# A change to a kernel

A Trainium2 kernel in Tile for eight cores. Each change is traced through the code before it is run; then its result is given, and at the end why.

## The reference

~~~python
import math
import jax, jax.numpy as jnp
from jax import lax
import numpy as np
D_MODEL = 1024
BATCH = 1
SEQ = 1024
DEPTH = 1
GRID_W = 64
N_HEADS_A = 8
HEAD_DIM = 64
W_ATTN = N_HEADS_A * HEAD_DIM
WIN_H = 8
WIN_W = 16
N_BLOCKS_B = 8
BLOCK_W = 64
W_LRU = N_BLOCKS_B * BLOCK_W
CONV_W = 4
C_LRU = 8.0
SPLITS = (W_ATTN, W_ATTN, W_ATTN, W_ATTN, W_LRU, W_LRU, D_MODEL, D_MODEL)
D_IN = sum(SPLITS)
ALPHA = (2 * DEPTH) ** 0.25
BETA = (8 * DEPTH) ** -0.25
LN_EPS = 1e-5
kernel_name = "hybrid_natten_rglru_deepnorm_encoder"
def layer_norm(x, g, b):
    xf = x.astype(jnp.float32)
    mu = jnp.mean(xf, axis=-1, keepdims=True)
    var = jnp.mean(jnp.square(xf - mu), axis=-1, keepdims=True)
    y = (xf - mu) * lax.rsqrt(var + LN_EPS)
    return (y * g.astype(jnp.float32) + b.astype(jnp.float32)).astype(x.dtype)
def neighbourhood_attention(q, k, v, rpb):
    B, S, H, Dh = q.shape
    rows = S // GRID_W
    kh = min(WIN_H, rows)
    r = jnp.arange(rows)
    c = jnp.arange(GRID_W)
    rs = jnp.clip(r - kh // 2, 0, rows - kh)
    cs = jnp.clip(c - WIN_W // 2, 0, GRID_W - WIN_W)
    key_r = rs[:, None] + jnp.arange(kh)[None, :]
    key_c = cs[:, None] + jnp.arange(WIN_W)[None, :]
    dr = key_r - r[:, None] + (WIN_H - 1)
    dc = key_c - c[:, None] + (WIN_W - 1)
    n_keys = kh * WIN_W
    scale = Dh ** -0.5
    q_rows = (q * scale).reshape(B, rows, GRID_W, H, Dh).transpose(1, 0, 2, 3, 4)
    def row_fn(args):
        q_row, kr, drr = args
        idx = (kr[None, :, None] * GRID_W + key_c[:, None, :]).reshape(GRID_W, n_keys)
        k_g = k[:, idx]
        v_g = v[:, idx]
        bias = rpb[:, drr[:, None, None], dc[None, :, :]]
        bias = bias.transpose(0, 2, 1, 3).reshape(H, GRID_W, n_keys).astype(jnp.float32)
        s = jnp.einsum('bqhd,bqnhd->bhqn', q_row, k_g).astype(jnp.float32) + bias[None]
        p = jax.nn.softmax(s, axis=-1).astype(v.dtype)
        return jnp.einsum('bhqn,bqnhd->bqhd', p, v_g)
    o = lax.map(row_fn, (q_rows, key_r, dr))
    return o.transpose(1, 0, 2, 3, 4).reshape(B, S, H * Dh)
def centred_depthwise_conv(u, w, b):
    S = u.shape[1]
    left = CONV_W // 2
    up = jnp.pad(u, ((0, 0), (left, CONV_W - 1 - left), (0, 0)))
    out = sum(up[:, j:j + S] * w[j] for j in range(CONV_W))
    return out + b
def _lin_combine(e1, e2):
    a1, b1 = e1
    a2, b2 = e2
    return a1 * a2, a2 * b1 + b2
def rg_lru(x, w_gate, b_gate, lam, reverse):
    B, S, W = x.shape
    xb = x.reshape(B, S, N_BLOCKS_B, BLOCK_W)
    g = jnp.einsum('bsnd,gnde->gbsne', xb, w_gate) + b_gate[:, None, None]
    g = jax.nn.sigmoid(g.astype(jnp.float32)).reshape(2, B, S, W)
    r_gate, i_gate = g[0], g[1]
    log_a = -C_LRU * jax.nn.softplus(-lam.astype(jnp.float32)) * r_gate
    a = jnp.exp(log_a)
    mult = jnp.sqrt(-jnp.expm1(2.0 * log_a))
    first = S - 1 if reverse else 0
    pos = jnp.arange(S)[None, :, None]
    mult = jnp.where(pos == first, 1.0, mult)
    bx = mult * i_gate * x.astype(jnp.float32)
    _, h = lax.associative_scan(_lin_combine, (a, bx), axis=1, reverse=reverse)
    return h.astype(x.dtype)
def hybrid_layer(x, w_in, rpb, conv_w, conv_b, gate_w, gate_b, lam, w_ba, w_bb, b_merge, w_out, ln_g, ln_b):
    B, S, D = x.shape
    proj = x @ w_in
    offs = list(np.cumsum(SPLITS)[:-1])
    q, k, v, z_a, u, z_b, g_a, g_b = jnp.split(proj, offs, axis=-1)
    hs = (B, S, N_HEADS_A, HEAD_DIM)
    attn = neighbourhood_attention(q.reshape(hs), k.reshape(hs), v.reshape(hs), rpb)
    y_a = attn * jax.nn.silu(z_a)
    u = centred_depthwise_conv(u, conv_w, conv_b)
    h = rg_lru(u, gate_w[0], gate_b[0], lam[0], False) + rg_lru(u, gate_w[1], gate_b[1], lam[1], True)
    y_b = h * jax.nn.silu(z_b)
    m = jax.nn.sigmoid(g_a + b_merge[0]) * (y_a @ w_ba) + jax.nn.sigmoid(g_b + b_merge[1]) * (y_b @ w_bb)
    out = m @ w_out
    return layer_norm(ALPHA * x + out, ln_g, ln_b)
def setup_float32(seed: int = 0) -> dict:
    key = jax.random.key(0)
    ks = jax.random.split(key, 16)
    f32 = jnp.float32
    D = D_MODEL
    x = jax.random.normal(ks[0], (BATCH, SEQ, D), f32)
    emb_ln_g = 1.0 + 0.01 * jax.random.normal(ks[1], (D,), f32)
    emb_ln_b = 0.01 * jax.random.normal(ks[2], (D,), f32)
    w_in = jax.random.normal(ks[3], (DEPTH, D, D_IN), f32) * D ** -0.5
    rpb = 0.1 * jax.random.normal(ks[4], (DEPTH, N_HEADS_A, 2 * WIN_H - 1, 2 * WIN_W - 1), f32)
    conv_w = jax.random.normal(ks[5], (DEPTH, CONV_W, W_LRU), f32) * CONV_W ** -0.5
    conv_b = 0.01 * jax.random.normal(ks[6], (DEPTH, W_LRU), f32)
    lru_gate_w = jax.random.normal(ks[7], (DEPTH, 2, 2, N_BLOCKS_B, BLOCK_W, BLOCK_W), f32) * BLOCK_W ** -0.5
    lru_gate_b = 0.01 * jax.random.normal(ks[8], (DEPTH, 2, 2, N_BLOCKS_B, BLOCK_W), f32)
    a_c = jax.random.uniform(ks[9], (DEPTH, 2, W_LRU), f32, 0.9, 0.999)
    a_base = a_c ** (1.0 / C_LRU)
    lru_lambda = jnp.log(a_base) - jnp.log1p(-a_base)
    w_branch_attn = jax.random.normal(ks[10], (DEPTH, W_ATTN, D), f32) * (W_ATTN ** -0.5) * BETA
    w_branch_lru = jax.random.normal(ks[11], (DEPTH, W_LRU, D), f32) * (W_LRU ** -0.5) * BETA
    b_merge = 0.01 * jax.random.normal(ks[12], (DEPTH, 2, D), f32)
    w_out = jax.random.normal(ks[13], (DEPTH, D, D), f32) * (D ** -0.5) * BETA
    ln_g = 1.0 + 0.01 * jax.random.normal(ks[14], (DEPTH, D), f32)
    ln_b = 0.01 * jax.random.normal(ks[15], (DEPTH, D), f32)
    return {"x": x, "emb_ln_g": emb_ln_g, "emb_ln_b": emb_ln_b, "w_in": w_in, "rpb": rpb,
            "conv_w": conv_w, "conv_b": conv_b, "lru_gate_w": lru_gate_w, "lru_gate_b": lru_gate_b,
            "lru_lambda": lru_lambda, "w_branch_attn": w_branch_attn, "w_branch_lru": w_branch_lru,
            "b_merge": b_merge, "w_out": w_out, "ln_g": ln_g, "ln_b": ln_b}
def reference_float32(x, emb_ln_g, emb_ln_b, w_in, rpb, conv_w, conv_b, lru_gate_w, lru_gate_b, lru_lambda,
              w_branch_attn, w_branch_lru, b_merge, w_out, ln_g, ln_b):
    h = layer_norm(x, emb_ln_g, emb_ln_b)
    for l in range(DEPTH):
        h = hybrid_layer(h, w_in[l], rpb[l], conv_w[l], conv_b[l], lru_gate_w[l], lru_gate_b[l],
                         lru_lambda[l], w_branch_attn[l], w_branch_lru[l], b_merge[l], w_out[l],
                         ln_g[l], ln_b[l])
    return h
_drawn_inputs = setup_float32
def setup_float32(seed=0):
    import zlib
    import numpy as np
    out = dict(_drawn_inputs(seed))
    spreads = {}
    factors = {'emb_ln_g': 5.257,
     'emb_ln_b': 4.091,
     'rpb': 8.0,
     'conv_b': 5.943,
     'lru_gate_b': 64.0,
     'w_branch_attn': 3.997,
     'b_merge': 35.963,
     'ln_g': 33.115,
     'ln_b': 32.956}
    for name, (base, spread) in spreads.items():
        noise = np.random.default_rng([zlib.crc32(name.encode()), seed]).standard_normal(out[name].shape)
        drawn = base * np.exp(spread * noise) if base else spread * noise
        out[name] = __import__('jax').numpy.asarray(drawn.astype(out[name].dtype))
    for name, factor in factors.items():
        out[name] = (out[name] * factor).astype(out[name].dtype)
    return out
def setup_inputs():
    return {k: jnp.asarray(v).astype(jnp.bfloat16) for k, v in setup_float32(0).items()}
def reference(**inputs):
    out = reference_float32(**{k: v.astype(jnp.float32) for k, v in inputs.items()})
    return jax.tree.map(lambda v: v.astype(jnp.bfloat16), out)
~~~

## The kernel

This version passes the check below.

~~~python
import contextlib
import math
import ml_dtypes
import numpy as np
import concourse.bass as bass
import concourse.tile as tile
from concourse import mybir
from concourse.replica_groups import get_cc_xor_peer_info
F32 = mybir.dt.float32
BF = mybir.dt.bfloat16
ACT = mybir.ActivationFunctionType
OP = mybir.AluOpType
AX = mybir.AxisListType
ALPHA = 2.0 ** 0.25
EPS = 1e-5
BIG = -(2.0 ** 20)
S8 = ("core_a", "core_b", "hbm")
GROUPS = [list(range(8))]
def input_shard_spec():
    return {
        "x": (None, S8, None),
        "rpb": (None, S8, None, None),
        "conv_w": (None, None, S8),
        "conv_b": (None, S8),
        "lru_gate_w": (None, None, None, S8, None, None),
        "lru_gate_b": (None, None, None, S8, None),
        "lru_lambda": (None, None, S8),
    }
def _mask_tables():
    rows, cols = 16, 64
    rs = np.clip(np.arange(rows) - 4, 0, 8)
    cs = np.clip(np.arange(cols) - 8, 0, 48)
    q = np.zeros((64, rows, cols), np.float32)
    k = np.zeros((64, rows, cols), np.float32)
    for a in range(9):
        q[a] = (rs == a)[:, None]
        kr = np.arange(rows)
        k[a] = np.where((kr >= a) & (kr < a + 8), 0.0, BIG)[:, None]
    for a in range(49):
        q[9 + a] = (cs == a)[None, :]
        kc = np.arange(cols)
        k[9 + a] = np.where((kc >= a) & (kc < a + 16), 0.0, BIG)[None, :]
    q = q.reshape(64, 2, 8, 4, 16)[:, :, ::-1, :, ::-1].transpose(0, 1, 3, 2, 4)
    return np.ascontiguousarray(q.reshape(64, 1024)).astype(ml_dtypes.bfloat16), k.reshape(64, 1024).astype(ml_dtypes.bfloat16)
def _route(arm, r, xor):
    p = get_cc_xor_peer_info(arm.logical, xor)
    return r ^ xor, p.peer_pid, p.peer_routing_id, p.peer_dma_mask
def _split_masks(routes, counts=None):
    counts = counts or [2] * len(routes)
    far = [i for i, t in enumerate(routes) if t[3] != 0xFFFF]
    near = [i for i, t in enumerate(routes) if t[3] == 0xFFFF]
    used = 0
    masks = [0] * len(routes)
    for i in far + near:
        n = 0
        for e in range(16):
            if n < counts[i] and (routes[i][3] >> e) & 1 and not (used >> e) & 1:
                masks[i] |= 1 << e
                used |= 1 << e
                n += 1
        assert n == counts[i]
    return masks
def _ap(t, offset, dims):
    return bass.AP(t, offset, dims)
def kernel(tc, ins, outs):
    nc = tc.nc
    out = outs[0]
    x = ins["x"]
    w_in = ins["w_in"]
    ET = mybir.EngineType
    def hd(a):
        return a.tensor if isinstance(a, bass.AP) else a
    qm_np, km_np = _mask_tables()
    bf = ml_dtypes.bfloat16
    ident_d = nc.inline_tensor(np.eye(128).astype(bf), name="ident_c")
    qm_d = nc.inline_tensor(qm_np, name="qmask_c")
    km_d = nc.inline_tensor(km_np, name="kmask_c")
    pid = {}
    with contextlib.ExitStack() as es:
        cp = es.enter_context(tc.sbuf_pool(name="const", bufs=1))
        wk = es.enter_context(tc.sbuf_pool(name="work", bufs=2))
        wk4 = es.enter_context(tc.sbuf_pool(name="work4", bufs=4))
        pm = es.enter_context(tc.psum_pool(name="pmm", bufs=4))
        pt = es.enter_context(tc.psum_pool(name="ptr", bufs=3))
        pv = es.enter_context(tc.psum_pool(name="ppv", bufs=1))
        dp = es.enter_context(tc.tile_pool(name="dram", bufs=1, space=bass.MemoryType.DRAM))
        es.enter_context(tc.manual_schedule(engines={ET.PE, ET.Activation, ET.SP, ET.DVE, ET.Pool}))
        def T(name, shape, dt=BF):
            return cp.tile(shape, dt, name=name)
        wr = T("wr", [128, 3, 8, 128])
        BASES = [2560, 2048, 512, 1024, 0, 1536]
        ident2 = T("ident2", [128, 128])
        ident = ident2[:, :]
        vecs = T("vecs", [32, 128])
        def wslice(j):
            nc.sync.dma_start(wr[:, j // 2, :, 64 * (j % 2):64 * (j % 2) + 64], w_in[0].rearrange("(k p) c -> p k c", p=128)[:, :, bass.ds(pid["sp"] * 64 + BASES[j], 64)])
        xo = T("xo", [128, 1024])
        PAD = 160
        rpad = dp.tile([1, PAD * 2 + 465], BF, name="rpad")
        rph = ins["rpb"][0, 0].rearrange("a b -> (a b)").unsqueeze(0)
        rt = rpad[:, :]
        hT = [T(f"hT{kk}", [128, 8, 2, 128]) for kk in range(4)]
        hx = es.enter_context(contextlib.ExitStack())
        cc = hx.enter_context(tc.collective(replica_groups=GROUPS, shared_outs=[h[:] for h in hT], sems=8))
        for c, q in ((0, nc.sync), (1, nc.scalar)):
            q.dma_start(xo[:, c * 512:(c + 1) * 512], x[0, :, c * 512:(c + 1) * 512])
        nc.scalar.dma_start(ident2[:], ident_d[:, :])
        nc.sync.dma_start(vecs[0:8, :], ins["emb_ln_g"][:].rearrange("(k p) -> k p", p=128))
        nc.gpsimd.dma_start(vecs[8:16, :], ins["emb_ln_b"][:].rearrange("(k p) -> k p", p=128))
        nc.gpsimd.dma_start(vecs[16:32, :], ins["b_merge"][0].rearrange("t (k p) -> (t k) p", p=128))
        pid["sp"] = nc.sync.partition_id()
        for j in range(4):
            wslice(j)
        gb = T("gb", [128, 2])
        cw = T("cw", [128, 4])
        lam = T("lam", [128, 1])
        cb = T("cb", [128, 1])
        nc.sync.dma_start(rpad[:, PAD:PAD + 465], rph)
        nc.sync.dma_start(_ap(rt.tensor, rt.offset + 0, [[PAD + 465, 2], [1, PAD]]), _ap(rph.tensor, rph.offset, [[0, 2], [1, PAD]]))
        for d in range(2):
            nc.sync.dma_start(cw[64 * d:64 * d + 64], _ap(hd(ins["conv_w"]), 0, [[1, 64], [64, 4]]), allow_slow_non_contiguous=True)
        nc.sync.dma_start(lam[:], ins["lru_lambda"][0].rearrange("a c -> (a c)").unsqueeze(1))
        nc.sync.dma_start(cb[:], _ap(hd(ins["conv_b"]), 0, [[0, 2], [1, 64], [1, 1]]), allow_slow_non_contiguous=True)
        for d in range(2):
            nc.sync.dma_start(gb[64 * d:64 * d + 64], _ap(hd(ins["lru_gate_b"]), 128 * d, [[1, 64], [64, 2]]), allow_slow_non_contiguous=True)
        warm = T("warm", [128, 512])
        nc.vector.memset(warm[:], 0.0)
        epsc = T("epsc", [128, 4], F32)
        for c, val in enumerate((EPS, EPS / (ALPHA * ALPHA), 1e-30, math.log(0.125 / ALPHA))):
            nc.vector.memset(epsc[:, c:c + 1], val)
        u2 = T("u2", [128, 1027])
        nc.gpsimd.memset(u2[:, 0:2], 0.0)
        nc.gpsimd.memset(u2[:, 1024:1027], 0.0)
        gw = T("gw", [128, 2, 128])
        nc.gpsimd.memset(gw[:], 0.0)
        nc.scalar.preload_act_table_set("natural_log_exp_and_others")
        qT = T("qT", [128, 1024])
        kT = T("kT", [128, 1024])
        def warmup(n):
            ps = pm.tile([128, 512], F32, name="mm")
            for _ in range(n):
                nc.tensor.matmul(ps[:], warm[:, 0:128], warm[:], start=True, stop=True)
        warmup(10)
        vT = T("vT", [128, 32], F32)
        hb = T("hb", [128, 16], F32)
        def vec_prep():
            vps = pm.tile([128, 32], BF, name="mm")
            nc.tensor.transpose(vps[:], vecs[:], ident[0:32, 0:32])
            nc.vector.tensor_copy(vT[:], vps[:])
            nc.vector.tensor_scalar(hb[:], vps[:, 16:32], 0.5, None, OP.mult)
        mvs = T("mvs", [128, 2], F32)
        rstd = T("rstd", [128, 1], F32)
        st1 = T("st1", [128, 2, 6], F32)
        ho = T("ho", [128, 8, 128])
        dn = T("dn", [128, 4, 128])
        ones = T("ones", [128, 128])
        nc.vector.memset(ones[:], 1.0)
        HS = [slice(0, 512), slice(512, 1024)]
        def own_stats():
            for c in range(2):
                nc.vector.bn_stats(st1[:, c, :], xo[:, HS[c]])
            nc.vector.bn_aggr(mvs[:], st1[:].rearrange("p a b -> p (a b)"))
            nc.scalar.activation(rstd[:], mvs[:, 1:2], ACT.Ln, bias=epsc[:, 0:1])
            nc.scalar.activation(rstd[:], rstd[:], ACT.Exp, scale=-0.5)
            nmr1 = T("nmr1", [128, 1], F32)
            nc.vector.scalar_tensor_tensor(nmr1[:], mvs[:, 0:1], -1.0, rstd[:], OP.mult, OP.mult)
            nc.vector.tensor_scalar(dn[:, 0, :], ident, rstd[:], None, OP.mult)
            nc.scalar.activation(dn[:, 2, :], ident, ACT.Copy, scale=nmr1[:])
            nc.vector.scalar_tensor_tensor(dn[:, 1, :], ident, rstd[:], dn[:, 0, :], OP.mult, OP.subtract)
            nc.vector.scalar_tensor_tensor(dn[:, 3, :], ident, nmr1[:], dn[:, 2, :], OP.mult, OP.subtract)
        def own_tr():
            tps = [pl.tile([128, 128], F32, name=nm) for pl, nm in ((pt, "tr"), (pt, "tr"), (pt, "tr"), (pv, "pv"), (pm, "mm"), (pm, "mm"), (pm, "mm"), (pm, "mm"))]
            for kk, ts in ((0, (0, 1)), (1, (0, 1)), (0, (2, 3)), (1, (2, 3)), (2, range(4)), (3, range(4))):
                for t in ts:
                    for k in (2 * kk, 2 * kk + 1):
                        nc.tensor.matmul(tps[k][:], xo[:, k * 128:(k + 1) * 128] if t < 2 else ones[:], dn[:, t, :], start=(t == 0), stop=(t == 3))
            return tps
        def own_ev(tps, kk):
            for k in (2 * kk, 2 * kk + 1):
                src = tps[k][:]
                if k % 2:
                    nc.scalar.activation(ho[:, k, :], src, ACT.Identity, scale=vT[:, k:k + 1], bias=vT[:, 8 + k:9 + k])
                else:
                    nc.vector.tensor_scalar(ho[:, k, :], src, vT[:, k:k + 1], vT[:, 8 + k:9 + k], OP.mult, OP.add)
        def h_send(cc):
            for arm in tc.SwitchCoreId([ET.Pool], n=128):
                r = arm.logical % 8
                own = [_route(arm, r, xr) for xr in (1, 2, 4, 6)]
                own_masks = _split_masks(own, [4, 4, 4, 4])
                pair = [own[0]] * 3
                pair_masks = _split_masks(pair, [5, 5, 5])
                def first(kk):
                    cc.remote_dma_fused([
                        bass.RemoteDMATransfer(dma_engine_mask=m, src=ho[:, 2 * kk:2 * kk + 2, :],
                                               dst=bass.Dst(hT[kk][:, r, :, :], rid=rid, pnc=pnc, write_sem=cc.sems[kk if i >= 1 else 4 + kk].sem))
                        for i, ((_, pnc, rid, _), m) in enumerate(zip(own, own_masks))])
                def second(kk):
                    cc.wait_inc(cc.sems[kk], 12, acquire=[hT[kk][:, r ^ xr, :, :] for xr in (2, 4, 6)])
                    cc.remote_dma_fused([
                        bass.RemoteDMATransfer(dma_engine_mask=m, src=hT[kk][:, r ^ xr, :, :],
                                               dst=bass.Dst(hT[kk][:, r ^ xr, :, :], rid=p[2], pnc=p[1], write_sem=cc.sems[4 + kk].sem))
                        for xr, p, m in zip((2, 4, 6), pair, pair_masks)])
                first(0)
                first(1)
                second(0)
                first(2)
                second(1)
                first(3)
                second(2)
                second(3)
        def proj(hf, c, ps=None, ks=range(8)):
            if ps is None:
                ps = pm.tile([128, 512], F32, name="mm")
            for k in ks:
                nc.tensor.matmul(ps[:].rearrange("p (r c) -> p r c", c=128), wr[:, c, k, :], hT[k // 2][:, 4 * hf:4 * hf + 4, k % 2, :], start=(k == 0), stop=(k == 7))
            return ps
        K0 = [0, 8, 24, 40]
        W = [24, 32, 32, 24]
        szb = T("szb", [64, 1024])
        sza = T("sza", [128, 1024])
        vN = T("vN", [128, 1024])
        vTt = T("vTt", [128, 4, 512])
        def ev_u2(ps, hf):
            nc.vector.tensor_copy(u2[0:64, 2 + hf * 512:2 + hf * 512 + 512], ps[64:128, :])
            nc.scalar.activation(u2[64:128, 1 + hf * 512:1 + hf * 512 + 512], ps[64:128, :], ACT.Copy)
        def silu_b1(ps, hf):
            nc.scalar.activation(szb[:, HS[hf]], ps[0:64, :], ACT.Tanh, scale=0.5)
        def silu_b2(ps, hf):
            sl = HS[hf]
            nc.vector.scalar_tensor_tensor(szb[:, sl], szb[:, sl], 1.0, ps[0:64, :], OP.add, OP.mult)
        def ev_k(ps, hf):
            nc.vector.tensor_scalar(kT[0:64, HS[hf]], ps[0:64, :], 0.125, None, OP.mult)
        def ev_v(ps, hf):
            nc.vector.tensor_scalar(vN[64:128, HS[hf]], ps[64:128, :], 0.25 / ALPHA, None, OP.mult)
            vn3 = vN[:, :].rearrange("p (r c) -> p r c", c=64)
            for g in range(4):
                nc.gpsimd.tensor_copy(vTt[64:128, g, 8 * W[g] * hf:8 * W[g] * (hf + 1)].rearrange("p (r c) -> p r c", c=W[g]), vn3[64:128, 8 * hf:8 * hf + 8, K0[g]:K0[g] + W[g]])
        def ev_q(ps, hf):
            src = ps[0:64, :].rearrange("p (r g c) -> p r g c", g=4, c=16)[:, ::-1, :, ::-1]
            dst = qT[0:64, HS[hf]].rearrange("p (g r c) -> p r g c", g=4, c=16)
            nc.vector.tensor_copy(dst, src)
        def silu_a1(ps, hf):
            nc.scalar.activation(sza[64:128, HS[hf]], ps[64:128, :], ACT.Tanh, scale=0.5)
        def silu_a2(ps, hf):
            sl = HS[hf]
            nc.vector.scalar_tensor_tensor(sza[64:128, sl], sza[64:128, sl], 1.0, ps[64:128, :], OP.add, OP.mult)
        lsm = T("lsm", [128, 6], F32)
        gbh = T("gbh", [128, 2], F32)
        cbf = T("cbf", [128, 1], F32)
        dg = T("dg", [128, 2, 2, 64])
        def lru_consts_act():
            nc.scalar.activation(lsm[:, 0:1], lam[:], ACT.Abs)
            nc.scalar.activation(lsm[:, 1:2], lsm[:, 0:1], ACT.Exp, scale=-1.0)
            nc.scalar.activation(lsm[:, 2:3], lsm[:, 1:2], ACT.Ln, bias=1.0)
        def lru_consts():
            nc.vector.tensor_scalar(lsm[:, 3:4], lam[:], -1.0, 0.0, OP.mult, OP.max)
            nc.vector.tensor_tensor(lsm[:, 3:4], lsm[:, 3:4], lsm[:, 2:3], OP.add)
            nc.vector.tensor_scalar(lsm[:, 4:5], lsm[:, 3:4], -4.0, None, OP.mult)
            nc.vector.tensor_scalar(lsm[:, 5:6], lsm[:, 3:4], 4.0, None, OP.mult)
            nc.vector.tensor_scalar(gbh[:], gb[:], 0.5, None, OP.mult)
            nc.vector.tensor_copy(cbf[:], cb[:])
        def lru_dg():
            for d in range(2):
                bc = [64, 2, 2, 64]
                nc.gpsimd.tensor_tensor(dg[64 * d:64 * d + 64], ident[64 * d:64 * d + 64, 64 * d:64 * d + 64].unsqueeze(1).unsqueeze(1).broadcast_to(bc),
                                        cw[64 * d:64 * d + 64, d:4:2].unsqueeze(2).unsqueeze(3).broadcast_to(bc), OP.mult)
        uc = T("uc", [128, 1024])
        tr_ = T("th_r", [128, 1024])
        ti = T("th_i", [128, 1024], F32)
        la = T("la", [128, 1024], F32)
        lq = T("lq", [128, 1024], F32)
        lm = T("lm", [128, 1024], F32)
        hh = T("hh", [128, 1024])
        hl = T("hl", [128, 1], F32)
        def lru_conv():
            pss = []
            for hf in range(2):
                ps = pt.tile([128, 512], F32, name="tr")
                for j in range(2):
                    nc.tensor.matmul(ps[:], dg[:, j, :, :].rearrange("p a b -> p (a b)"), u2[:, hf * 512 + 2 * j:hf * 512 + 2 * j + 512], start=(j == 0), stop=(j == 1))
                pss.append(ps)
            nc.scalar.activation(uc[0:64, HS[0]], pss[0][0:64, :], ACT.Identity, bias=cbf[0:64, :])
            nc.scalar.activation(uc[64:128, HS[0]], pss[1][64:128, ::-1], ACT.Identity, bias=cbf[64:128, :])
            nc.vector.tensor_scalar(uc[64:128, HS[1]], pss[0][64:128, ::-1], cbf[64:128, :], None, OP.add)
            nc.vector.tensor_scalar(uc[0:64, HS[1]], pss[1][0:64, :], cbf[0:64, :], None, OP.add)
        def lru_gate(c, g, dst):
            ps = pt.tile([128, 512], F32, name="tr")
            nc.tensor.matmul(ps[:], gw[:, g, :], uc[:, HS[c]], start=True, stop=True)
            nc.scalar.activation(dst[:, HS[c]], ps[:], ACT.Tanh, scale=0.5, bias=gbh[:, g:g + 1])
        def lru_la(c):
            sl = HS[c]
            nc.scalar.activation(la[:, sl], tr_[:, sl], ACT.Exp, scale=lsm[:, 4:5], bias=lsm[:, 4:5])
            nc.gpsimd.tensor_tensor(lm[:, sl], la[:, sl], la[:, sl], OP.mult)
        def lru_lq(c):
            sl = HS[c]
            nc.scalar.activation(lq[:, sl], tr_[:, sl], ACT.Tanh, scale=lsm[:, 5:6], bias=lsm[:, 5:6])
            nc.gpsimd.tensor_tensor(lm[:, sl], lm[:, sl], lq[:, sl], OP.mult)
            nc.gpsimd.tensor_tensor(lm[:, sl], lm[:, sl], lq[:, sl], OP.add)
        def lru_i(c):
            sl = HS[c]
            nc.vector.scalar_tensor_tensor(ti[:, sl], ti[:, sl], 1.0, uc[:, sl], OP.add, OP.mult)
        def lru_ln(c):
            sl = HS[c]
            nc.scalar.activation(lm[:, sl], lm[:, sl], ACT.Ln, bias=epsc[:, 2:3])
        def lru_sq(c):
            sl = HS[c]
            nc.scalar.activation(lm[:, sl], lm[:, sl], ACT.Exp, scale=0.5, bias=epsc[:, 3:4])
        def lru_x(c):
            sl = HS[c]
            if c == 0:
                nc.gpsimd.memset(lm[:, 0:1], 0.125 / ALPHA)
            nc.gpsimd.tensor_tensor(ti[:, sl], ti[:, sl], lm[:, sl], OP.mult)
        def lru_scan(c):
            sl = HS[c]
            init = 0.0 if c == 0 else hl[:, 0:1]
            nc.vector.tensor_tensor_scan(hh[:, sl], la[:, sl], ti[:, sl], init, OP.mult, OP.add)
            if c == 0:
                nc.vector.tensor_copy(hl[:], hh[:, 511:512])
        yt = T("yt", [128, 1024])
        hs = T("hs", [64, 1024])
        def lru_shift(hf):
            nc.scalar.activation(hs[:, HS[hf]], hh[64:128, HS[1 - hf]][:, ::-1], ACT.Copy)
        def lru_y(hf):
            sl = HS[hf]
            nc.vector.tensor_tensor(hs[:, sl], hh[0:64, sl], hs[:, sl], OP.add)
            nc.vector.tensor_tensor(yt[0:64, sl], hs[:, sl], szb[:, sl], OP.mult)
        KIND = [0, 1, 1, 2]
        bias = T("bias", [128, 6, 384])
        gate_d = dp.tile([1, 8], BF, name="gate_d")
        ub = dp.tile([3, 16, 23 * 32], BF, name="ub")
        def late_small_loads():
            q = nc.gpsimd
            for d in range(2):
                q.dma_start(gw[64 * d:64 * d + 64, :, 64 * d:64 * d + 64],
                            ins["lru_gate_w"][0, d, :, 0].rearrange("g d e -> d g e"))
        wg = T("wg", [128, 8, 2048])
        wb = T("wb", [128, 4, 1024])
        wa = T("wa", [128, 4, 1024])
        wo = T("wo", [128, 4, 1024])
        wo2 = [wg[:, 0:4, 1536:2048], wg[:, 4:8, 1536:2048]]
        lngb = T("lngb", [128, 2, 1024])
        def bulk_loads():
            q = nc.sync
            ut = ub[:, :, :]
            for s in range(3):
                q.dma_start(ub[s].rearrange("p (r j) -> p r j", j=32),
                            _ap(rt.tensor, rt.offset + PAD - 4 * 31 - 8 * s, [[1, 16], [31, 23], [1, 32]]))
            def wgl(c):
                q.dma_start(wg[:, :, c * 512:(c + 1) * 512],
                            w_in[0].rearrange("(k p) c -> p k c", p=128)[:, :, 3072 + c * 512:3072 + (c + 1) * 512])
            def biasl(R, s):
                q.dma_start(bias[:, R * 3 + s, :],
                            _ap(ut.tensor, ut.offset + s * 16 * 736 + (4 - 4 * R) * 32, [[32, 8], [736, 16], [1, 384]]))
            for t in range(3):
                biasl(0, t)
            yield
            q.dma_start(gate_d[:, :], hT[3][0:1, 0, 0, 0:8])
            wslice(4)
            wslice(5)
            wgl(0)
            q.dma_start(qT[64:128, :], qm_d[:, :])
            q.dma_start(kT[64:128, :], km_d[:, :])
            for t in range(3):
                biasl(1, t)
            for c in range(1, 4):
                wgl(c)
            q.dma_start(lngb[:, 0, :], _ap(hd(ins["ln_g"]), 0, [[0, 128], [1, 1024]]))
            q.dma_start(lngb[:, 1, :], _ap(hd(ins["ln_b"]), 0, [[0, 128], [1, 1024]]))
            q.dma_start(wa[:], ins["w_branch_attn"][0].rearrange("(j p) n -> p j n", p=128))
            q.dma_start(wb[:], ins["w_branch_lru"][0].rearrange("(j p) n -> p j n", p=128))
            yield
        def wol(h):
            nc.sync.dma_start(wo[:, :, HS[h]], ins["w_out"][0, 0:512, HS[h]].rearrange("(k p) n -> p k n", p=128))
        def mid_loads():
            nc.sync.dma_start(gate_d[:, :], yt[64:65, 1016:1024])
            wol(0)
        def late_loads(h):
            if h == 0:
                nc.sync.dma_start(gate_d[:, :], yt[0:1, 504:512])
                wol(1)
            nc.sync.dma_start(wo2[h], ins["w_out"][0, 512:1024, h * 512:(h + 1) * 512].rearrange("(k p) n -> p k n", p=128))
        va = T("va", [128, 4, 4, 128])
        k3 = kT[:, :].rearrange("p (r c) -> p r c", c=64)
        z3 = sza[:, :].rearrange("p (r c) -> p r c", c=64)
        y3 = yt[:, :].rearrange("p (r c) -> p r c", c=64)
        vps_ = []
        def v_tr():
            vps2 = pt.tile([128, 4, 4, 64], BF, name="tr")
            for rc in range(4):
                for g in range(4):
                    nc.tensor.transpose(vps2[:, rc, g, :], vTt[64:128, g, 4 * W[g] * rc:4 * W[g] * rc + 128], ident[64:128, 64:128])
            vps_.append(vps2)
        def v_ev():
            nc.vector.tensor_copy(va[:, :, :, 64:128], vps_[0][:])
        def att_s(R, g):
            ps = pm.tile([128, 12 * W[g]], F32, name="mm")
            qs = slice(R * 512 + g * 128, R * 512 + g * 128 + 128)
            nc.tensor.matmul(ps[:], qT[:, qs], k3[:, 4 * R:4 * R + 12, K0[g]:K0[g] + W[g]], start=True, stop=True)
            return ps, R, g
        def att_m(sc):
            ps, R, g = sc
            w = W[g]
            c0 = 8 if g == 3 else 0
            b3 = bias[:, R * 3 + KIND[g], :].rearrange("p (r c) -> p r c", c=32)[:, :, c0:c0 + w]
            mx = wk4.tile([128, 1], F32, name="mx")
            ng = wk4.tile([128, 12 * w], F32, name=f"ng{w}")
            v3 = "p (r c) -> p r c"
            nc.vector.tensor_tensor_reduce(ng[:].rearrange(v3, c=w), ps[:].rearrange(v3, c=w), b3, -1.0, 3.0e38, OP.add, OP.min, mx[:])
            return ng, mx
        def att_e(mxs):
            ng, mx = mxs
            n = ng.shape[1]
            p = wk4.tile([128, n], BF, name=f"p{n}")
            sm = wk4.tile([128, 1], F32, name="sm")
            nc.scalar.activation(p[:], ng[:], ACT.Exp, bias=mx[:], scale=-1.0, accum_out=sm[:])
            return p, sm
        def att_me(ps):
            return att_e(att_m(ps))
        def att_n(pair):
            p, sm = pair
            rv = wk4.tile([128, 1], F32, name="rv")
            nc.vector.reciprocal(rv[:], sm[:])
            nc.vector.tensor_scalar(p[:], p[:], rv[:], None, OP.mult)
            return p
        def att_t(R, g, p, act=False):
            kw = 4 * W[g]
            tp = pt.tile([128, 3, 128], BF, name="tr")
            for c in range(3):
                nc.tensor.transpose(tp[0:kw, c, :], p[:, c * kw:(c + 1) * kw], ident)
            pT = wk4.tile([128, 3, 128], BF, name="pT")
            if act:
                nc.scalar.activation(pT[0:kw], tp[0:kw], ACT.Copy)
            else:
                nc.vector.tensor_copy(pT[0:kw], tp[0:kw])
            return pT
        def att_v(R, g, pT, po):
            kw = 4 * W[g]
            for c in range(3):
                nc.tensor.matmul(po[:, g, :], va[0:kw, R + c, g, :], pT[0:kw, c, :], start=(c == 0), stop=(c == 2))
        def att_out(R, po):
            nc.vector.tensor_tensor(y3[64:128, 8 * R:8 * R + 8, :].rearrange("p r (g c) -> p g r c", c=16),
                                    po[64:128, :, ::-1].rearrange("p g (r c) -> p g r c", c=16),
                                    z3[64:128, 8 * R:8 * R + 8, :].rearrange("p r (g c) -> p g r c", c=16), OP.mult)
        sg = T("sg", [128, 16, 128])
        gps = {}
        def gate_mm(mc):
            if mc % 4 == 0:
                gps[mc // 4] = pt.tile([128, 4, 128], F32, name="tr") if mc // 4 == 1 else pm.tile([128, 4, 128], F32, name="mm")
            ps = gps[mc // 4]
            for k in range(8):
                nc.tensor.matmul(ps[:, mc % 4, :], wg[:, k, mc * 128:(mc + 1) * 128], ho[:, k, :], start=(k == 0), stop=(k == 7))
        def gate_act(b4):
            for m in range(4):
                mc = b4 * 4 + m
                nc.scalar.activation(sg[:, mc, :], gps[b4][:, m, :], ACT.Tanh, scale=0.5, bias=hb[:, mc:mc + 1])
        def sends(cc, moves):
            for arm in tc.SwitchCoreId([ET.Pool], n=128):
                r = arm.logical % 8
                routes = [_route(arm, r, xr) for xr in range(8)]
                masks = _split_masks(routes)
                for p0, dst_t, sem in moves:
                    cc.remote_dma_fused([
                        bass.RemoteDMATransfer(dma_engine_mask=m, src=yt[p0:p0 + 64, d * 128:(d + 1) * 128],
                                               dst=bass.Dst(dst_t[64 * (r % 2):64 * (r % 2) + 64, r // 2, :], rid=rid, pnc=pnc, write_sem=sem.sem))
                        for (d, pnc, rid, _), m in zip(routes, masks)])
        bps = {}
        def branch_b(hb2):
            pb = pt.tile([128, 4, 128], F32, name="tr")
            for m in range(4):
                mc = hb2 * 4 + m
                for j in range(4):
                    nc.tensor.matmul(pb[:, m, :], wb[:, j, mc * 128:(mc + 1) * 128], ybr[:, j, :], start=(j == 0), stop=(j == 3))
            bps[hb2] = pb
        mT = T("mT", [128, 8, 128])
        aps = {}
        def branch_a(hb2):
            pa = pt.tile([128, 4, 128], F32, name="tr")
            for m in range(4):
                mc = hb2 * 4 + m
                for j in range(4):
                    nc.tensor.matmul(pa[:, m, :], wa[:, j, mc * 128:(mc + 1) * 128], yar[:, j, :], start=(j == 0), stop=(j == 3))
            t1 = cp.tile([128, 4, 128], F32, name=f"t1_{hb2}")
            nc.vector.scalar_tensor_tensor(t1[:], sg[:, hb2 * 4:hb2 * 4 + 4, :], 1.0, pa[:], OP.add, OP.mult)
            aps[hb2] = t1
        def branch_m(hb2, n):
            for a in range(0, 4, n):
                t2 = wk4.tile([128, n, 128], F32, name=f"t2_{n}")
                nc.vector.scalar_tensor_tensor(t2[:], sg[:, 8 + hb2 * 4 + a:8 + hb2 * 4 + a + n, :], 1.0, bps[hb2][:, a:a + n, :], OP.add, OP.mult)
                nc.vector.tensor_tensor(mT[:, hb2 * 4 + a:hb2 * 4 + a + n, :], t2[:], aps[hb2][:, a:a + n, :], OP.add)
        loads = bulk_loads()
        next(loads)
        own_stats()
        late_small_loads()
        nc.gpsimd.memset(va[:, :, :, 0:64], 0.0)
        nc.gpsimd.memset(vTt[64:128, 0:4:3, 384:416], 0.0)
        vec_prep()
        tps = own_tr()
        for kk in range(4):
            own_ev(tps, kk)
        for arm in tc.SwitchCoreId([ET.DVE], n=128):
            for kk in range(4):
                nc.vector.tensor_copy(hT[kk][:, arm.logical % 8, :, :], ho[:, 2 * kk:2 * kk + 2, :])
        h_send(cc)
        for kk in range(4):
            cc.wait_inc(cc.sems[4 + kk], 19, acquire=[hT[kk][:]])
        next(loads)
        hx.close()
        lru_dg()
        ybr = T("ybr", [128, 4, 128])
        yar = T("yar", [128, 4, 128])
        hx = es.enter_context(contextlib.ExitStack())
        cc = hx.enter_context(tc.collective(replica_groups=GROUPS, shared_outs=[ybr[:], yar[:]], sems=2))
        sb_, sa_ = cc.sems
        warmup(11)
        lru_consts_act()
        nc.scalar.preload_act_table_set("exp_and_others")
        lru_consts()
        pz0 = pz1 = pk0 = None
        for kk in range(4):
            ks = (2 * kk, 2 * kk + 1)
            pz0 = proj(0, 0, pz0, ks)
            pz1 = proj(1, 0, pz1, ks)
            pk0 = proj(0, 1, pk0, ks)
        ev_u2(pz0, 0)
        ev_u2(pz1, 1)
        pk1 = proj(1, 1, None, range(4))
        silu_b1(pz0, 0)
        silu_b1(pz1, 1)
        ev_k(pk0, 0)
        ev_v(pk0, 0)
        silu_b2(pz0, 0)
        lru_conv()
        proj(1, 1, pk1, range(4, 8))
        ev_v(pk1, 1)
        silu_b2(pz1, 1)
        lru_gate(0, 0, tr_)
        lru_gate(0, 1, ti)
        pq0 = proj(0, 2, None, range(4))
        ev_k(pk1, 1)
        lru_gate(1, 0, tr_)
        lru_gate(1, 1, ti)
        proj(0, 2, pq0, range(4, 8))
        lru_i(0)
        lru_la(0)
        lru_lq(0)
        ev_q(pq0, 0)
        lru_i(1)
        silu_a1(pq0, 0)
        tiles = [(R, g) for R in range(2) for g in range(4)]
        ps_, pts, pns, pe_ = {}, {}, {}, {}
        pq1 = proj(1, 2, None, range(2))
        v_tr()
        v_ev()
        ps_[0] = att_s(*tiles[0])
        pe_[0] = att_me(ps_[0])
        silu_a2(pq0, 0)
        lru_la(1)
        ps_[1] = att_s(*tiles[1])
        proj(1, 2, pq1, range(2, 6))
        ps_[2] = att_s(*tiles[2])
        proj(1, 2, pq1, range(6, 8))
        pns[0] = att_n(pe_[0])
        pe_[1] = att_me(ps_[1])
        pe_[2] = att_me(ps_[2])
        pns[1] = att_n(pe_[1])
        ev_q(pq1, 1)
        lru_lq(1)
        silu_a1(pq1, 1)
        pos_ = [pv.tile([128, 4, 128], F32, name="pv"), None]
        for i in range(8):
            if i > 1 and i + 1 < 8:
                pns[i + 1] = att_n(pe_[i + 1])
            pts[i] = att_t(*tiles[i], pns[i], act=(i > 5))
            if i + 3 < 8:
                ps_[i + 3] = att_s(*tiles[i + 3])
                pe_[i + 3] = att_me(ps_[i + 3])
            if i == 5:
                pos_[1] = pm.tile([128, 4, 128], F32, name="mm")
            if i == 0:
                pns[2] = att_n(pe_[2])
                silu_a2(pq1, 1)
                nc.scalar.preload_act_table_set("natural_log_exp_and_others")
            elif i == 1:
                lru_ln(0)
            elif i == 2:
                lru_sq(0)
                lru_x(0)
            elif i == 3:
                lru_ln(1)
            elif i == 4:
                lru_sq(1)
                lru_x(1)
            elif i == 6:
                lru_scan(0)
            elif i == 7:
                lru_scan(1)
            gate_mm(i)
            if i > 0:
                att_v(*tiles[i - 1], pts[i - 1], pos_[tiles[i - 1][0]])
            if i == 6:
                att_out(0, pos_[0])
        att_v(*tiles[7], pts[7], pos_[1])
        nc.scalar.preload_act_table_set("exp_and_others")
        lru_shift(1)
        att_out(1, pos_[1])
        mid_loads()
        lru_shift(0)
        gate_act(0)
        gate_act(1)
        for mc in range(8, 16):
            gate_mm(mc)
        gate_act(2)
        lru_y(1)
        lru_y(0)
        sends(cc, ((64, yar, sa_), (0, ybr, sb_)))
        late_loads(0)
        late_loads(1)
        gate_act(3)
        cc.wait_inc(sa_, 16, acquire=[yar[:]])
        cc.wait_inc(sb_, 16, acquire=[ybr[:]])
        branch_a(0)
        branch_a(1)
        branch_b(0)
        branch_m(0, 2)
        branch_b(1)
        parts = [(0, 512), (512, 768), (768, 896), (896, 1024)]
        pos = [pm.tile([128, c1 - c0], F32, name="mm") for c0, c1 in parts]
        for pi, (c0, c1) in enumerate(parts):
            for kc in range(c0 // 128, c1 // 128):
                nc.tensor.matmul(pos[pi][:, kc * 128 - c0:kc * 128 - c0 + 128], ho[:, kc, :], ident, start=(kc * 128 == c0), stop=False, skip_group_check=True)
        branch_m(1, 4)
        hx.close()
        nc.scalar.preload_act_table_set("natural_log_exp_and_others")
        fin = T("fin", [128, 1024])
        st2 = T("st2", [128, 4, 6], F32)
        for kh in range(2):
            for pi, (c0, c1) in enumerate(parts):
                for k in range(4 * kh, 4 * kh + 4):
                    nc.tensor.matmul(pos[pi][:], mT[:, k, :], wo[:, k, c0:c1] if kh == 0 else wo2[c0 // 512][:, k - 4, c0 % 512:c0 % 512 + c1 - c0], start=False, stop=(k == 7), skip_group_check=True)
        for pi in range(4):
            nc.vector.bn_stats(st2[:, pi, :], pos[pi][:])
        mv2 = T("mv2", [128, 2], F32)
        nc.vector.bn_aggr(mv2[:], st2[:].rearrange("p a b -> p (a b)"))
        rs2 = T("rs2", [128, 1], F32)
        nmr = T("nmr", [128, 1], F32)
        tn = T("tn", [128, 512], F32)
        t1b = T("t1b", [128, 512])
        nc.scalar.activation(rs2[:], mv2[:, 1:2], ACT.Ln, bias=epsc[:, 1:2])
        nc.scalar.activation(rs2[:], rs2[:], ACT.Exp, scale=-0.5)
        for n in range(2):
            sl = slice(256 * n, 256 * n + 256)
            nc.vector.scalar_tensor_tensor(tn[:, sl], pos[0][:, sl], mv2[:, 0:1], lngb[:, 0, sl], OP.subtract, OP.mult)
            nc.vector.scalar_tensor_tensor(fin[:, sl], tn[:, sl], rs2[:], lngb[:, 1, sl], OP.mult, OP.add)
            if n == 0:
                nc.vector.scalar_tensor_tensor(nmr[:], mv2[:, 0:1], -1.0, rs2[:], OP.mult, OP.mult)
        for c0, c1, src in ((0, 256, pos[1][:]), (256, 384, pos[2][:]), (384, 512, pos[3][:])):
            nc.scalar.activation(t1b[:, c0:c1], src, ACT.Identity, scale=rs2[:], bias=nmr[:])
        for n in range(2):
            sl = slice(256 * n, 256 * n + 256)
            hi = slice(512 + 256 * n, 768 + 256 * n)
            nc.vector.tensor_tensor(t1b[:, sl], t1b[:, sl], lngb[:, 0, hi], OP.mult)
            nc.vector.tensor_tensor(fin[:, hi], t1b[:, sl], lngb[:, 1, hi], OP.add)
        ga = T("ga", [128, 8, 1024])
        FS = [slice(256 * n, 256 * n + 256) for n in range(4)]
        with tc.collective(replica_groups=GROUPS, shared_outs=[ga[:]], sems=8) as cc:
            for arm in tc.SwitchCoreId([mybir.EngineType.Pool], n=128):
                r = arm.logical % 8
                if r == 0:
                    cc.wait_entry_barrier(synchronizes=[ga[:]])
                    for n in range(4):
                        cc.wait_inc(cc.sems[2 * n], 3 * 16, acquire=[ga[:, 1:4, FS[n]]])
                        cc.wait_inc(cc.sems[2 * n + 1], 4 * 8, acquire=[ga[:, 4:8, FS[n]]])
                else:
                    _, pnc, rid, mask = _route(arm, r, r)
                    for n in range(4):
                        cc.remote_dma(ga[:, r, FS[n]], fin[:, FS[n]], remote_sem=cc.sems[2 * n + (r >= 4)], pid=pnc, routing_id=rid, dma_engine_mask=mask)
        o3 = out[0].rearrange("(r p) f -> p r f", p=128)
        for arm in tc.SwitchCoreId([ET.SP, ET.Activation], n=128):
            if arm.logical % 8 == 0:
                for sl in (FS[0], FS[1], HS[1]):
                    nc.scalar.dma_start(o3[:, 0, sl], fin[:, sl])
                for n in range(4):
                    nc.sync.dma_start(o3[:, 1:4, FS[n]], ga[:, 1:4, FS[n]])
                    nc.sync.dma_start(o3[:, 4:8, FS[n]], ga[:, 4:8, FS[n]])
~~~

## The check

Each version is built for the chip and then run in the instruction-level simulator with its race detector on. The run must end, and the outputs must be finite and agree with the reference within bounds. A version can fail by a data race, a semaphore race, a deadlock, NaN or inf, wrong values, a read of memory that it has not written, or a refusal by the build. The simulator fills memory that was never written with NaN and refuses most reads of bytes that still belong to an earlier tile. Tile gives a tile its slot at its first write; tiles of one tag take their slots in the order in which the code first writes them, while other ready work may be reordered; a deadlock over slots is found when the kernel is built.

## Change 1, to the kernel above

~~~diff
--- before.py
+++ after.py
@@ -126,7 +126,7 @@
         warm = T("warm", [128, 512])
         nc.vector.memset(warm[:], 0.0)
         epsc = T("epsc", [128, 4], F32)
-        for c, val in enumerate((EPS, EPS / (ALPHA * ALPHA), 1e-30, math.log(0.125 / ALPHA))):
+        for c, val in enumerate((EPS, EPS / (ALPHA * ALPHA), 1e-30, 0.0)):
             nc.vector.memset(epsc[:, c:c + 1], val)
         u2 = T("u2", [128, 1027])
         nc.gpsimd.memset(u2[:, 0:2], 0.0)
@@ -299,12 +299,9 @@
         def lru_i(c):
             sl = HS[c]
             nc.vector.scalar_tensor_tensor(ti[:, sl], ti[:, sl], 1.0, uc[:, sl], OP.add, OP.mult)
-        def lru_ln(c):
-            sl = HS[c]
-            nc.scalar.activation(lm[:, sl], lm[:, sl], ACT.Ln, bias=epsc[:, 2:3])
         def lru_sq(c):
             sl = HS[c]
-            nc.scalar.activation(lm[:, sl], lm[:, sl], ACT.Exp, scale=0.5, bias=epsc[:, 3:4])
+            nc.scalar.activation(lm[:, sl], lm[:, sl], ACT.Sqrt, scale=(0.125 / ALPHA) ** 2)
         def lru_x(c):
             sl = HS[c]
             if c == 0:
@@ -416,12 +413,16 @@
             return p, sm
         def att_me(ps):
             return att_e(att_m(ps))
-        def att_n(pair):
-            p, sm = pair
+        def att_r(pair):
             rv = wk4.tile([128, 1], F32, name="rv")
-            nc.vector.reciprocal(rv[:], sm[:])
+            nc.vector.reciprocal(rv[:], pair[1][:])
+            return pair[0], rv
+        def att_p(pr):
+            p, rv = pr
             nc.vector.tensor_scalar(p[:], p[:], rv[:], None, OP.mult)
             return p
+        def att_n(pair):
+            return att_p(att_r(pair))
         def att_t(R, g, p, act=False):
             kw = 4 * W[g]
             tp = pt.tile([128, 3, 128], BF, name="tr")
@@ -567,47 +568,44 @@
         lru_lq(1)
         silu_a1(pq1, 1)
         pos_ = [pv.tile([128, 4, 128], F32, name="pv"), None]
+        gates = [[0, 1], [2], [3], [4], [5], [6], [7], [8]]
         for i in range(8):
-            if i > 1 and i + 1 < 8:
-                pns[i + 1] = att_n(pe_[i + 1])
-            pts[i] = att_t(*tiles[i], pns[i], act=(i > 5))
+            pts[i] = att_t(*tiles[i], pns[i], act=(0 < i < 5))
+            nr = att_r(pe_[i + 1]) if 1 < i + 1 < 8 else None
             if i + 3 < 8:
                 ps_[i + 3] = att_s(*tiles[i + 3])
                 pe_[i + 3] = att_me(ps_[i + 3])
-            if i == 5:
-                pos_[1] = pm.tile([128, 4, 128], F32, name="mm")
+            if nr:
+                pns[i + 1] = att_p(nr)
             if i == 0:
                 pns[2] = att_n(pe_[2])
                 silu_a2(pq1, 1)
-                nc.scalar.preload_act_table_set("natural_log_exp_and_others")
-            elif i == 1:
-                lru_ln(0)
-            elif i == 2:
+            elif i == 4:
+                nc.scalar.preload_act_table_set("sqrt_and_others")
                 lru_sq(0)
+                lru_sq(1)
                 lru_x(0)
-            elif i == 3:
-                lru_ln(1)
-            elif i == 4:
-                lru_sq(1)
                 lru_x(1)
-            elif i == 6:
+                nc.scalar.preload_act_table_set("exp_and_others")
+            elif i == 5:
+                pos_[1] = pm.tile([128, 4, 128], F32, name="mm")
+            elif i == 7:
                 lru_scan(0)
-            elif i == 7:
-                lru_scan(1)
-            gate_mm(i)
+                lru_shift(1)
+            for mc in gates[i]:
+                gate_mm(mc)
             if i > 0:
                 att_v(*tiles[i - 1], pts[i - 1], pos_[tiles[i - 1][0]])
-            if i == 6:
+            if i == 5:
                 att_out(0, pos_[0])
         att_v(*tiles[7], pts[7], pos_[1])
-        nc.scalar.preload_act_table_set("exp_and_others")
-        lru_shift(1)
         att_out(1, pos_[1])
         mid_loads()
+        lru_scan(1)
         lru_shift(0)
         gate_act(0)
         gate_act(1)
-        for mc in range(8, 16):
+        for mc in range(9, 16):
             gate_mm(mc)
         gate_act(2)
         lru_y(1)
~~~

### Trace

Step 1. The hunks in order.
(a) `epsc` column 3 changes from `math.log(0.125 / ALPHA)` to `0.0`; an SBUF constant.
(b) `lru_ln` goes, and `lru_sq` becomes one `ACT.Sqrt` on `lm` with scale `(0.125 / ALPHA) ** 2` and no bias tile.
(c) `att_n` is split into `att_r` (reciprocal of `sm` into `rv`) and `att_p` (in-place multiply of `p` by `rv`).
(d) The eight-trip loop is reordered: `att_t` comes first, its evacuation is on ACT for i = 1..4, `att_r`/`att_p` surround the next score tile, table preloads move, `pos_[1]` keeps i = 5, the lru steps move to i = 4 and 7, `gate_mm` follows `gates`, and `att_out(0)` moves to i = 5. Tags `mm`, `tr`, `rv`, `pT`, `p288`, `p384` and `sm` are touched.
(e) After the loop: `lru_shift(1)` has moved into trip 7, `lru_scan(1)` comes after `mid_loads()`, and gates 9..15 remain.

Step 2. Does anything still need the old `epsc` column 3? The only reader was the removed line `bias=epsc[:, 3:4]`. Columns 0, 1 and 2 are unchanged, and column 2 has merely lost its reader. Harmless.

Step 3. Is the Sqrt the same function? Before: exp(0.5·ln(lm + 1e-30) + ln(0.125/ALPHA)) = (0.125/ALPHA)·sqrt(lm). Now: sqrt(lm·(0.125/ALPHA)²), the same value. Can `lm` be negative and give NaN? `lq` is tanh(c·t + c) with c = `lsm[:, 5:6]`, which is nonnegative, and t is a tanh result, not below -1, so `lq` is at least 0. `lm` = la²·lq + lq is then at least 0. At t = -1 the fused affine gives exactly 0 and sqrt gives 0. No NaN arises here.

Step 4. Are the tables right? ACT order at i = 4: the Copy of `att_t(4)`, the Exp of tile 7 (`i + 3 = 7`), then `preload_act_table_set("sqrt_and_others")`, two Sqrts, then `preload_act_table_set("exp_and_others")`. No Exp follows within the loop; trips 5 to 7 on ACT hold only the Copy of `lru_shift(1)`. The Tanh of `gate_act` meets the exp set, which the Trainium skill's ScalarE page says contains tanh. The Ln near the end still has its own preload of the natural-log set. Tables are in order.

Step 5. Which tile is normalised when? Before the loop: `pns[0] = att_n(pe_[0])` and `pns[1] = att_n(pe_[1])`.
Trip 0: `nr = att_r(pe_[i + 1]) if 1 < i + 1 < 8 else None` has i + 1 = 1, so `nr` is None. Then `if i == 0: pns[2] = att_n(pe_[2])`, so tile 2's `p` is multiplied by 1/sm.
Trip 1: i + 1 = 2, and 1 < 2 < 8 holds, so `att_r(pe_[2])` runs. `pe_[2]` is still the pair (p, sm). `sm` was never rewritten, so `rv` is again 1/sm. `if nr: pns[i + 1] = att_p(nr)` multiplies the same `p[:]` in place once more. The old guard was `if i > 1 and i + 1 < 8`, which left trip 1 out.
Trip 2: `att_t(*tiles[2], pns[2], ...)` transposes p/sm². Trip 2 also normalises tile 3, once; trip 6 normalises tile 7, once; trip 7 has i + 1 = 8 and none.
So tile 2 alone, (R, g) = (0, 2), is divided twice by its row sum.

Step 6. Could something cancel the second division? `att_v` multiplies by `va`, and `att_out` by `sza`; neither renormalises. Could `sm` be 1 in every row? `att_m` yields the row extremum, and `att_e` gives exp of the difference, so `sm` is 1 plus the other terms. Scores are wide: `emb_ln_g` is scaled by 5.257, so q and k spread near 5 and q·k/8 spreads in the high twenties. Softmax is peaked, and many rows have `sm` near 1. With about 128 keys, the gap between the largest two is roughly exponential with mean near 9, so about one row in ten has a gap below 1, where the weights shrink by a quarter to a half. The rms relative error in that tile's attention output comes to about 15 %.

Step 7. Does that reach the output? The tile covers 128 of the 1024 tokens, for every head since each core holds one. `w_branch_attn` is scaled by 3.997, so the attention branch is large next to ALPHA·h. Layer norm runs over features and cannot undo the loss in particular heads. Errors of order ten percent in an eighth of the tokens should stand out from bf16 noise, though the bounds are not printed.

Step 8. Slots of `mm` (4). Trip 0: `pq1`, `ps3` and `gps[0]`; `pq1` is last read by `silu_a2(pq1, 1)` on DVE in trip 0, before the later score reads. Trips 1 to 4 hold `gps[0]` and at most the current scores. Trip 5 adds `pos_[1]`, first written by `att_v` of tile 4 in that trip. Trip 7 adds `gps[2]` through `gate_mm(8)`, and `gps[3]` at mc = 12 makes four. It fits with nothing waiting backwards.

Step 9. Slots of `tr` (3): `gps[1]` starts at i = 3 (mc = 4) and lives until `gate_act(1)`; two slots serve the transposes, each freed by a Copy or `tensor_copy` that depends only on PE work already issued. The four `rv` and `sm` slots suffice: `sm` 2 is read at trip 1 ahead of the Exp of tile 4 that allocates `sm` 4. No cycle is found.

Step 10. The lru order: `lru_scan(0)` at trip 7 follows `lru_x(0)` of trip 4; `lru_shift(1)` reads `hh[64:128, HS[0]]`, which scan 0 wrote. `lru_scan(1)` precedes `lru_shift(0)`, which reads HS[1], and it starts from `hl`, written by scan 0. `mid_loads` reads `yt[64:65, 1016:1024]` after `att_out(1)`. `att_out(0)` at trip 5 follows `att_v` of tile 3 in trip 4. All ordered by tile dependences.

Step 11. Weighing. The double normalisation of tile 2 is certain on every schedule and yields finite but shrunken attention weights. No hang, race or unwritten read shows. The remaining doubt is whether peaked softmax rows keep the error inside the unseen bounds. The forecast is wrong values.

Verdict before the run: it gives wrong values (chance of passing: 9 in 100).

### Result

The version gave wrong values.

~~~text
AssertionError: relative error 3.813884e-02 > 2e-2
assert 0.038138835579445786 < 0.02
~~~

## Trying a fix

Step 5 found this fault: under the guard `1 < i + 1 < 8`, tile 2 is normalised in both trip 0 and trip 1. The assertion reports relative error 3.813884e-02 against the 2e-2 bound. The repair must leave one normalisation; narrowing the guard restores the old loop's tile coverage, 3 to 7.

~~~diff
--- before.py
+++ after.py
@@ -572,5 +572,5 @@
         for i in range(8):
             pts[i] = att_t(*tiles[i], pns[i], act=(0 < i < 5))
-            nr = att_r(pe_[i + 1]) if 1 < i + 1 < 8 else None
+            nr = att_r(pe_[i + 1]) if 2 < i + 1 < 8 else None
             if i + 3 < 8:
                 ps_[i + 3] = att_s(*tiles[i + 3])
~~~

Tiles 0 and 1 are normalised before the loop, tile 2 in trip 0, and tiles 3 to 7 in trips 2 to 6, once each and before their transposes. The patch only removes one reciprocal and one multiply, and adds no tile or slot demand. The remaining risk is a smaller numerical error from the Sqrt path hidden under the first; its algebra matches, so a pass is expected. Chance of passing: 95 in 100.

The patched version passed the check.

The pass confirms that the one-token guard cures the fault: each tile's `p` is now scaled once. No order is added and no part of the change is given up. Dropping `pns[2] = att_n(pe_[2])` in trip 0 would be another place to mend, untried. The Sqrt, table and loop hunks passed only together, so none is proven alone, and the patched version was not run on a chip.

## Why change 1 failed

The rule comes from the code: `att_p` writes its product back into `p` while `sm` stays as it was, so a repeated call divides again, and each tile may pass `att_p` once. Before the change the guard `i > 1 and i + 1 < 8` began at tile 3 and kept the guarded call off tiles 0 to 2, which are normalised elsewhere: 0 and 1 before the loop, 2 in trip 0. A chip would compute the same wrong product (not run there), since nothing in it depends on timing.

The trace in hindsight. The forecast was right, by the real cause. Step 5 decided it, by running the guard for trips 0, 1 and 2. The failing result settles the doubt left in steps 7 and 11 about the unseen bounds, and the pass of the patched version bears out that the doubled scaling alone put the output outside them. Step 6's "about one row in ten" and "about 15 %" are estimates that no run shows. The slot counts of steps 8 and 9 fit both builds, neither of which reported a deadlock.

To carry over. When a loop guard is rewritten around an in-place scaling that is also called outside the guard, list for each tile every call that scales it, and check that the count is one.
